# A change to a kernel

A Trainium2 kernel in raw Bass. Each change is traced through the code before it is run; then its result is given, and at the end why.

## The inputs

From the reference program:

~~~python
D_MODEL = 1024
BATCH = 1
SEQ = 256
DEPTH = 2
CHUNK = 64
N_EVEN = (DEPTH + 1) // 2
N_ODD = DEPTH // 2
EPS = 1e-6
NEG_INF = -1e30
HEAD_DIM = 64
A_HEADS = 8
A_KV_HEADS = 2
A_GROUP = A_HEADS // A_KV_HEADS
A_WINDOW = 128
A_WIN_CHUNKS = A_WINDOW // CHUNK
B_HEADS = 8
B_LEFT_CHUNKS = 8
B_MAX_REL = 256
A_Q_W = A_HEADS * HEAD_DIM
A_KV_W = A_KV_HEADS * HEAD_DIM
B_W = B_HEADS * HEAD_DIM
IN_W = A_Q_W + 2 * A_KV_W + 3 * B_W
IN_SPLITS = [A_Q_W, A_Q_W + A_KV_W, A_Q_W + 2 * A_KV_W, A_Q_W + 2 * A_KV_W + B_W, A_Q_W + 2 * A_KV_W + 2 * B_W]
MIX_W = A_Q_W + B_W
C_HEADS = 16
C_Q_LORA = 384
C_KV_LORA = 256
C_NOPE = 64
C_ROPE = 32
C_QK = C_NOPE + C_ROPE
C_V = 64
ROPE_THETA = 10000.0
Q_BLOCK = 128
D_FF = 2816
N_EXPERTS = 8
TOP_K = 2
EXPERT_FF = 3584
kernel_name = "hybrid_chunk_causal_swa_u2_mla_moe"
~~~

The reference program's inputs, by name, type and shape:

~~~text
x: float32 [1, 256, 1024]
ev_attn_norm: float32 [1, 1024]
ev_w_in: float32 [1, 1024, 2304]
ev_a_q_norm: float32 [1, 64]
ev_a_k_norm: float32 [1, 64]
ev_a_sinks: float32 [1, 8]
ev_b_q_norm: float32 [1, 64]
ev_b_k_norm: float32 [1, 64]
ev_b_rel_bias: float32 [1, 8, 513]
ev_w_out: float32 [1, 1024, 1024]
ev_ffn_norm: float32 [1, 1024]
ev_w_gate: float32 [1, 1024, 2816]
ev_w_up: float32 [1, 1024, 2816]
ev_w_down: float32 [1, 2816, 1024]
od_attn_norm: float32 [1, 1024]
od_w_dq: float32 [1, 1024, 384]
od_q_a_norm: float32 [1, 384]
od_w_uq: float32 [1, 384, 1536]
od_w_dkv: float32 [1, 1024, 288]
od_kv_a_norm: float32 [1, 256]
od_w_ukv: float32 [1, 256, 2048]
od_q_norm: float32 [1, 96]
od_k_norm: float32 [1, 96]
od_w_o: float32 [1, 1024, 1024]
od_ffn_norm: float32 [1, 1024]
od_router: float32 [1, 1024, 8]
od_e_gate: float32 [1, 8, 1024, 3584]
od_e_up: float32 [1, 8, 1024, 3584]
od_e_down: float32 [1, 8, 3584, 1024]
~~~

## The kernel

This version passes the check below. Parts that the changes do not touch are left out, as marked.

~~~python
from contextlib import ExitStack
import numpy as np
import concourse.bass as bass
from concourse import mybir
ALU = mybir.AluOpType
ACT = mybir.ActivationFunctionType
AX = mybir.AxisListType
F32 = mybir.dt.float32
F32R = mybir.dt.float32r
I32 = mybir.dt.int32
U32 = mybir.dt.uint32
P = 128
D = 1024
KD = D // P
SEQ = 256
# ... lines 16 to 20 left out
HD = 64
A_HEADS, A_KV, B_HEADS = 8, 2, 8
IN_W = 2304
MAX_REL = 256
C_HEADS, C_NOPE, C_ROPE, C_V = 16, 64, 32, 64
C_QK = C_NOPE + C_ROPE
Q_LORA, KV_LORA = 384, 256
D_FF = 2816
N_EXP = 8
E_FF = 3584
CAP = 128
OVER = 3
SLOTS = N_EXP + OVER
NW = 512
RING = 7
# ... lines 36 to 41 left out
HEADS0 = A_HEADS + B_HEADS
HEADS = HEADS0 + C_HEADS
KBUFS = 4
LANES = 128 + 256
CHUNKS = (2, 2, 2, 1)
ORDER0 = (0, 1, 4, 5, 2, 3, 6, 7, 8, 9, 10, 11, 12, 13, 14, 15)
TILE0 = (0, 1, 0, 1, 2, 3, 2, 3, 4, 4, 5, 5, 6, 6, 7, 7)
TILE_STEP = {0: 0, 1: 1, 4: 2, 5: 3, 8: 4, 10: 5, 12: 6, 14: 7}
STEPS0 = HEADS0 + 5
IN_COLS = ((0, NW), (NW, NW), (2 * NW, NW), (3 * NW, NW // 2), (3 * NW + NW // 2, NW))
# ... lines 52 to 57 stand in the diff
C_TOK = C_ROT + TB * 2 * C_ROPE
C_ALL = C_TOK + TB
G_FWD = {0: 0, 1: KD, 2: 2 * KD, 3: 3 * KD}
G_QA = 4 * KD
G_KVA = G_QA + Q_LORA // P
G_AQ = G_KVA + KV_LORA // P
G_AK, G_BQ, G_BK, G_CQ, G_CK = (G_AQ + i for i in range(1, 6))
G_ALL = G_CK + 1
# ... lines 66 to 82 left out
    for b, at, keys in ((0, 0, P), (1, P, 2 * P)):
# ... lines 84 to 97 left out
def plan(w):
    pieces, quarters = [], []
    def add(stage, src, nk, n, place, kind="", c=0):
        per = 2 if n <= NW else 1
        first = len(quarters)
        for k in ROW_ORDER.get((stage, c), range(0, nk, per)):
            quarters.append((len(pieces), k, min(per, nk - k)))
        pieces.append(dict(stage=stage, src=src, nk=nk, n=n, place=place, kind=kind, c=c, per=per,
                           q0=first, q1=len(quarters)))
    def cols(ap, c0, n):
        return ap[0, :, c0:c0 + n].rearrange("(k p) n -> p k n", p=P)
# ... lines 109 to 112 left out
    place = 3
    chunks = [(c0, min(NW, D_FF - c0)) for c0 in range(0, D_FF, NW)]
    down = lambda c: w["w_down"][0, chunks[c][0]:sum(chunks[c]), :].rearrange("(k p) n -> p k n", p=P)
    for c, (c0, n) in enumerate(chunks):
        for kind, name in (("gate", "w_gate"), ("up", "w_up")):
            add("ffn", cols(w[name], c0, n), KD, n, place % RING, kind, c)
            place += 1
        for d in [c - 1] * (c > 0) + [c] * (c == len(chunks) - 1):
            add("ffn", down(d), chunks[d][1] // P, D, place % RING, "down", d)
            place += 1
    small = [("dq", cols(w["w_dq"], 0, Q_LORA), KD, Q_LORA),
             ("dkv", cols(w["w_dkv"], 0, KV_LORA + C_ROPE), KD, KV_LORA + C_ROPE)]
    small += [("uq", cols(w["w_uq"], j * NW, NW), Q_LORA // P, NW) for j in range(3)]
# ... lines 126 to 133 stand in the diff
    last = len(CHUNKS) - 1
    for c, parts in enumerate(CHUNKS):
        order += [("gate", c, p) for p in range(parts)] + [("up", c, p) for p in range(parts)]
# ... lines 137 to 143 left out
def trunk(nc, a, out):
# ... lines 145 to 148 left out
    pieces, quarters = plan(weights)
# ... lines 150 to 158 left out
    stage_pieces = lambda s: [n for n, p in enumerate(pieces) if p["stage"] == s]
    with ExitStack() as ctx:
        def sb(name, shape, dt=F32):
            return ctx.enter_context(nc.sbuf_tensor(name, shape, dt))
        def sem(name):
            return ctx.enter_context(nc.semaphore(name))
# ... lines 165 to 167 left out
        xres = sb("xres", [P, TB, D])
        h = sb("h", [P, TB, D])
        hT_hi = sb("hT_hi", [P, KD, SEQ], F32R)
        hT_lo = sb("hT_lo", [P, KD, SEQ], F32R)
# ... lines 172 to 179 left out
        g_cols = sb("g_cols", [P, G_ALL])
# ... lines 181 to 194 left out
        ident = cst[:, C_ID:C_ID + P]
        NORM = 66
# ... lines 197 to 204 left out
        qkT = hf[:, 0:1024].rearrange("p (b n) -> p b n", b=2)
# ... lines 206 to 213 left out
        pT = [y[:, 0:LANES], y[:, LANES:2 * LANES], acf[:, LANES:2 * LANES]]
# ... lines 215 to 223 left out
        bank = [ctx.enter_context(nc.psum_tensor(f"bank{i}", [P, NW], F32)) for i in range(8)]
# ... lines 225 to 229 left out
        quarter_used = sem("quarter_used")
# ... lines 231 to 250 left out
        copied_act = sem("copied_act")
        copied_dve = sem("copied_dve")
        x_added = sem("x_added")
# ... lines 254 to 261 left out
        normed_pool = sem("normed_pool")
        braw_loaded = sem("braw_loaded")
        bias_ready = sem("bias_ready")
# ... lines 265 to 270 stand in the diff
        max_ready = sem("max_ready")
        exp_ready = sem("exp_ready")
        p_ready = sem("p_ready")
        p_turned = sem("p_turned")
        pT_ready = sem("pT_ready")
        pv_done = sem("pv_done")
        o_hi = sem("o_hi")
        o_lo = sem("o_lo")
# ... lines 279 to 288 left out
        lin = []
        na = nd = 0
        for s in ("in", "dq", "dkv", "uq", "ukv", "o"):
            for j, n in enumerate(stage_pieces(s)):
                add = s == "o"
                na, nd = na + (not add), nd + (not add)
# ... lines 295 to 298 left out
        stage_lin = lambda s: [(i, c) for i, c in enumerate(lin) if c["stage"] == s]
        def sources(g):
            if g < A_HEADS:
                kvh = g // (A_HEADS // A_KV)
                return (lambda t: proj[:, t, A_Q + g * HD:A_Q + (g + 1) * HD],
                        lambda t: proj[:, t, A_K + kvh * HD:A_K + (kvh + 1) * HD],
                        lambda t: proj[:, t, A_V + kvh * HD:A_V + (kvh + 1) * HD], HD)
            if g < HEADS0:
                b = g - A_HEADS
                return (lambda t: proj[:, t, B_Q + b * HD:B_Q + (b + 1) * HD],
                        lambda t: proj[:, t, B_K + b * HD:B_K + (b + 1) * HD],
                        lambda t: proj[:, t, B_V + b * HD:B_V + (b + 1) * HD], HD)
            c = g - HEADS0
            return (lambda t: qc[:, t, c * C_QK:(c + 1) * C_QK],
                    lambda t: kbuf[:, g % KBUFS, t, :],
                    lambda t: kv[:, t, c * 128 + C_NOPE:(c + 1) * 128], C_QK)
# ... lines 315 to 333 left out
        def in_copy(i, t):
            n = lin[i]["n"]
            dst, src = dest["in"](t, i, n), bank[4 + 2 * (i % 2) + t][:, 0:n]
            if i == 0:
                dst = dst.rearrange("p (g two d) -> p two g d", two=2, d=HD)
                src = src.rearrange("p (two g d) -> p two g d", two=2, d=HD)
# ... lines 340 to 347 left out
        def turns_k(u):
            return u == 0 or u >= A_HEADS // 2
        def gate_bank(c):
# ... lines 351 to 357 stand in the diff
        cnt = sb("cnt", [P, 4, N_EXP])
        ids_f = sb("ids_f", [P, 4])
        ids = sb("ids", [1, 4], I32)
# ... lines 361 to 406 left out
        FACTOR = {"in": (NORM, rinv_ready, 1), "dq": (NORM, rinv_ready, 3), "dkv": (NORM, rinv_ready, 3),
# ... lines 408 to 414 left out
        def _(sp):
# ... lines 416 to 433 left out
            for n, p in enumerate(pieces):
                if n == 0:
                    continue
                if n == 1:
                    for j in range(4):
                        sp.dma_start(ring[:, 1, j * QUARTER:(j + 1) * QUARTER].rearrange("p (k n) -> p k n", k=2),
                                     p["src"][:, 2 * j:2 * j + 2, :])\
                          .then_inc(second_arrived[j] if j < 3 else arrived[p["place"]], 16)
# ... lines 442 to 447 left out
                if before:
                    sp.wait_ge(lo_ready, pieces[before[-1]]["q1"])
                if p["stage"] == "ffn" and p["place"] >= 5 and all(pieces[m]["stage"] != "ffn" for m in before):
                    sp.wait_ge(pv_done, HEADS0)
                if p["stage"] == "ffn" and p["place"] == 2:
                    sp.wait_ge(head_ss, HEAD_SUMS0)
                dst = ring[:, p["place"], 0:p["nk"] * p["n"]].rearrange("p (k n) -> p k n", k=p["nk"])
                sp.dma_start(dst, p["src"]).then_inc(arrived[p["place"]], 16)
            def load(e, i, kind, c, part):
                at = sum(CHUNKS[:c]) * NW
                rows = D // CHUNKS[c]
                if kind == "down":
                    src = a["od_e_down"][0, bass.ds(e, 1), at + part * NW:at + (part + 1) * NW, :].rearrange(
                        "o (k p) n -> p (o k) n", p=P)
                else:
                    src = a["od_e_" + kind][0, bass.ds(e, 1), part * rows:(part + 1) * rows,
                                            at:at + CHUNKS[c] * NW].rearrange("o (k p) n -> p (o k) n", p=P)
                dst = ring[:, i % RING, :].rearrange("p (k n) -> p k n", k=src.shape[1])
                sp.dma_start(dst, src).then_inc(arrived[i % RING], 16)
            for i, (kind, c, part) in enumerate(order):
                if i < RING:
                    before = [m for m in range(len(pieces)) if pieces[m]["place"] == i]
                    sp.wait_ge(lo_ready, pieces[before[-1]]["q1"])
# ... lines 471 to 475 left out
                if i == RING - 1:
                    sp.wait_ge(x_added, X_ADDS[3])
                    sp.dma_start(out[0].rearrange("(t p) d -> p t d", p=P), xres[:, :, :]).then_inc(x_stored, 16)
# ... lines 479 to 485 left out
            with sp.If(over > 0):
                with sp.Fori(0, over) as o:
                    e = sp.value_load(ids[0:1, bass.ds(o, 1)], min_val=0, max_val=N_EXP - 1)
                    for i, (kind, c, part) in enumerate(order):
# ... lines 490 to 495 left out
            sp.wait_ge(x_stored, 16)
        def lat_at(k):
# ... lines 498 to 504 stand in the diff
                    pe.matmul(bank[6][:, :], aT_hi[:, 1, 0:P], aT_hi[:, 1:3, :].rearrange("p a n -> p (a n)"),
                              start=True, stop=True)
            def logits(k):
                pe.wait_ge(hT_lo_ready, 3 * KD + k + 1)
                es = slice(k * N_EXP, (k + 1) * N_EXP)
                return three(bank[4][0:N_EXP, 0:SEQ], aT_hi[:, 0, es], aT_lo[:, 0, es], hT_hi[:, k, :], hT_lo[:, k, :],
                             k == 0, k == KD - 1)
            for k in range(KD // 2):
                logits(k)
            for t in range(TB):
                pe.wait_ge(x_added, X_ADDS[3] - TB + t + 1)
                for k in range(KD // 2, KD):
                    mm = pe.transpose(late_bank(k)[:, t * P:(t + 1) * P], xres[:, t, k * P:(k + 1) * P], ident)
                    if t == TB - 1:
                        mm.then_inc(hT_turned, 1)
            idle_matmuls(3)
            for k in range(KD // 2, KD):
                mm = logits(k)
            mm.then_inc(logits_done, 1)
            pe.wait_ge(logits_copied, 1)
            for t in range(TB):
                mm = pe.transpose(bank[4][:, SEQ + t * N_EXP:SEQ + (t + 1) * N_EXP],
                                  logitsT[:, t * P:(t + 1) * P], ident[0:N_EXP, 0:N_EXP])
            mm.then_inc(logits_done, 1)
# ... lines 529 to 538 left out
            def first_rows():
                pe.wait_ge(h_ready, 2)
                pe.wait_ge(first_hot, 1)
                for k in range(KD):
                    for t in range(TB):
                        mm = pe.matmul(bank[1 + k // 4 * 2][:, (k % 4) * P:(k % 4 + 1) * P],
                                       h[:, t, k * P:(k + 1) * P], oh[:, t, 0:CAP], start=(t == 0), stop=(t == 1))
                    if k % 4 == 3:
                        mm.then_inc(rows_turned, 1)
            def place():
                for t in range(TB):
                    mm = pe.matmul(bank[7][:, 0:3], oh[:, t, 0:CAP], pick_t[:, t, :], start=(t == 0), stop=(t == 1))
                mm.then_inc(placed, 1)
            def turn_rows():
                for k in range(KD):
                    mm = pe.transpose(bank[1 + k // 4 * 2][:, (k % 4) * P:(k % 4 + 1) * P],
                                      he[:, k * P:(k + 1) * P], ident)
                    if k % 4 == 3:
                        mm.then_inc(rows_turned, 1)
            def out(b):
                return bank[b][:, :].rearrange("p (a n) -> p a n", a=4)
            def quarter(s, q):
# ... lines 561 to 574 left out
                mm.then_inc(quarter_used, 1)
# ... lines 576 to 582 left out
            with pe.Fori(0, slots) as s:
                def turn(c):
                    pe.wait_ge(e_hidden, s * NCH + (c + 1))
                    for part in range(CHUNKS[c]):
                        for b in range(4):
                            mm = pe.transpose(bank[6 + part][:, b * P:(b + 1) * P],
                                              y[:, part * NW + b * P:part * NW + (b + 1) * P], ident)
                    mm.then_inc(e_turned, 1)
# ... lines 591 to 617 left out
        def _(pe):
            normed = {stage_pieces(s)[0]: n for n, s in enumerate(("in", "ffn", "dq"))}
            def three(dst, hi, lo, whi, wlo, first, final):
# ... lines 621 to 633 stand in the diff
                            at = (k - k0) * p["n"] + o
                            mm = three(dst(t, o // NW)[:, 0:m], s_hi(k, t), s_lo(k, t),
                                       w_hi[:, q % SPLITS, at:at + m], w_lo[:, q % SPLITS, at:at + m],
# ... lines 637 to 643 stand in the diff
                    return k == 0 and p["c"] == 0, k == p["nk"] - 1 and p["c"] == 1
                if p["kind"] != "down":
                    return k == 0, k == p["nk"] - 1
                lastc = max(x["c"] for x in pieces if x["kind"] == "down")
# ... lines 648 to 653 stand in the diff
                        pe.wait_ge(x_loaded[b // 2], 16)
                    else:
                        pe.wait_ge(x_added, X_ADDS[n] - 2 * TB + TB * (b // 2 + 1))
                    for kk in range(2):
# ... lines 658 to 664 stand in the diff
                pe.wait_ge(copied_dve, of["nd"])
                for k in ks:
                    for t in range(TB):
# ... lines 668 to 673 stand in the diff
                        prev = lin[i - 2]
                        pe.wait_ge(copied_act, prev["na"])
# ... lines 676 to 690 stand in the diff
                    pe.wait_ge(copied_act, lin[i - 2]["na"])
                    pe.wait_ge(copied_dve, lin[i - 2]["nd"])
                product(q, lambda t, half: bank[4 + 2 * (i % 2) + t], sT(hT_hi), sT(hT_lo))
            def out_quarter(q):
                n, k0, _ = quarters[q]
                k = 4 * pieces[n]["c"] + k0
                if k == 0:
                    pe.wait_ge(copied_act, lin[4]["na"])
                    pe.wait_ge(copied_dve, lin[4]["nd"])
                pe.wait_ge(o_lo, max(ORDER0.index(2 * k), ORDER0.index(2 * k + 1)) + 1)
# ... lines 701 to 703 left out
            def heads0():
                for i in range(STEPS0):
                    if i in TILE_STEP:
# ... lines 707 to 709 left out
                        else:
                            pe.wait_ge(qkT_ready, 2 * u)
                        if i == A_HEADS:
                            pe.wait_ge(normed_pool, 1)
                        for t in range(TB):
                            mm = pe.transpose(bank[0][:, t * P:(t + 1) * P], q_pair(u, t), ident)
                        if turns_k(u):
                            for t in range(TB):
                                mm = pe.transpose(bank[0][:, SEQ + t * P:SEQ + (t + 1) * P], k_pair(u, t), ident)
                        mm.then_inc(qk_turned, 2)
                    n = i - 1
                    if 0 <= n < HEADS0:
                        u = TILE0[n]
                        pe.wait_ge(qkT_ready, 2 * u + 2)
# ... lines 724 to 729 left out
                        pe.matmul(bank[1][:, P:LANES], q[:, P:SEQ], k, start=True, stop=True).then_inc(scored, 1)
                    n = i - 4
                    if 0 <= n < HEADS0:
                        pe.wait_ge(p_ready, n + 1)
                        if n:
                            pe.wait_ge(pT_ready, n)
                        for m in range(3):
                            mm = pe.transpose(bank[2][:, m * P:(m + 1) * P], pn[:, n % 2, m * P:(m + 1) * P], ident)
                        mm.then_inc(p_turned, 1)
                    n = i - 5
                    if 0 <= n < HEADS0:
                        pe.wait_ge(pT_ready, n + 1)
                        if n >= 2:
                            pe.wait_ge(o_lo, n - 1)
                        o = o_psum0(n)
                        pe.matmul(o, v_of(n, 0), pT[n % 2][:, 0:SEQ], start=True, stop=False)
                        pe.matmul(o[:, P:SEQ], v_of(n, 1), pT[n % 2][:, SEQ:LANES], start=False, stop=True)\
                          .then_inc(pv_done, 1)
                    for q in SLOT.get(i, ()):
                        if q < pieces[4]["q1"]:
                            in_quarter(q)
                        else:
                            out_quarter(q)
            def attention(g0, g1):
                for i in range(g0, g1 + 5):
                    if i < g1:
                        qs, ks, _, w = sources(i)
                        if i >= HEADS0:
                            pe.wait_ge(k_ready, i - HEADS0 + 1)
                        for j, src in enumerate((qs(0), qs(1), ks(0), ks(1))):
                            mm = pe.transpose(bank[i % 2][0:w, j * P:(j + 1) * P], src, ident)
                        mm.then_inc(qk_turned, 1)
                    j = i - 1
# ... lines 763 to 768 stand in the diff
                        buf = qkT[0:w, j % 2, :]
                        pe.matmul(s[:, 0:P], buf[:, 0:P], buf[:, SEQ:SEQ + P], start=True, stop=True)
# ... lines 771 to 793 stand in the diff
                def turn(c):
                    pe.wait_ge(hidden_ready, c + 1)
                    for b in range(width[c] // P):
                        for t in range(TB):
                            at = (b % 2) * SEQ + t * P
                            mm = pe.transpose(bank[2 * (c % 2) + b // 2][:, at:at + P],
                                              act_t[:, t, b * P:(b + 1) * P], ident)
                    mm.then_inc(hidden_turned, 1)
# ... lines 802 to 827 left out
            pe.transpose(bank[7][:, 0:G_ALL], g_rows[:, :], ident[0:G_ALL, 0:G_ALL]).then_inc(gains_turned, 1)
# ... lines 829 to 838 left out
            turn_norm(2)
            projection("dq", sT(hT_hi), sT(hT_lo))
            projection("dkv", sT(hT_hi), sT(hT_lo))
            pe.wait_ge(lat_lo, 3)
            projection("uq", sT(aT_hi), sT(aT_lo))
            pe.wait_ge(lat_lo, 5)
            projection("ukv", lambda k, t: aT_hi[:, 3 + k, t * P:(t + 1) * P],
# ... lines 846 to 852 stand in the diff
        def experts_act(act, link):
            act.wait_ge(gain_row_loaded, 32)
            act.activation(aT_hi[:, 0, 0:KD * N_EXP], router, ACT.Copy)\
               .then_inc(e_once, 1)
            act.activation(rt[:, 0:1], eps[:, 0:1], ACT.Sqrt)
            def half_squares(half, col):
                act.wait_ge(x_added, X_ADDS[3] - TB + TB * half)
                for t in range(TB):
                    o = act.activation(gsf[:, t * NW:(t + 1) * NW], xres[:, t, half * NW:(half + 1) * NW], ACT.Square,
                                       accum_out=ss[:, col + t:col + t + 1])
                return o
# ... lines 864 to 870 stand in the diff
                if q == 0:
                    act.wait_ge(arrived[0], 16 * (uses[0] + 1))
                act.wait_ge(quarter_used, NQ - (NQ - 1 - q) % SPLITS)
                act.activation(e_hi_at[q], eights(ring[:, 0, q * QUARTER:(q + 1) * QUARTER]), ACT.Copy)\
# ... lines 875 to 882 stand in the diff
            for k in range(KD // 2, KD):
                high(k)
            link(half_squares(1, NORM))
            for t in range(TB):
                o = act.activation(rt[:, NORM + t:NORM + t + 1], ss[:, NORM + t:NORM + t + 1], ACT.Sqrt,
                                   bias=ss[:, 2 + t:3 + t], scale=1.0 / D)
# ... lines 889 to 895 left out
            for t in range(TB):
                o = act.activation(route[:, 13, t:t + 1], route[:, 12, t:t + 1], ACT.Exp,
                                   scale=rinv[:, NORM + t:NORM + t + 1])
            o.then_inc(e_once, 1)
            def take_gathered(first):
                for m in range(2):
                    act.wait_ge(rows_turned, first + m)
# ... lines 903 to 911 left out
            act.activation(cur_pair, next_pair, ACT.Copy).then_inc(gate_taken, 1)
            with act.Fori(0, slots) as s:
                def split(q):
# ... lines 915 to 918 left out
                    act.wait_ge(quarter_used, s * EQ + (NQ + same_place_before(q) + 1))
                    act.activation(e_hi_at[place_of(q)], eights(ring[:, i % RING, j * QUARTER:(j + 1) * QUARTER]),
                                   ACT.Copy).then_inc(hi_ready, 1)
# ... lines 922 to 926 left out
                for i, (kind, c, part) in enumerate(order):
# ... lines 928 to 932 left out
                    if kind == "gate" and whole:
                        act.wait_ge(quarter_used, s * EQ + (NQ + 4 * (i + 1)))
# ... lines 935 to 955 left out
        def _(act):
# ... lines 957 to 962 left out
            def split_to(q1):
                while split[0] < min(q1, NQ):
                    q = split[0]
                    n, k0, kn = quarters[q]
                    p = pieces[n]
                    if n == 0:
                        act.wait_ge(first_arrived[q], 16)
                    elif n == 1 and q - p["q0"] < 3:
                        act.wait_ge(second_arrived[q - p["q0"]], 16)
                    elif n == 1:
                        act.wait_ge(arrived[p["place"]], 16)
                    elif k0 == 0:
                        act.wait_ge(arrived[p["place"]], 16 * (p["turn"] + 1))
                    if q >= SPLITS:
                        act.wait_ge(quarter_used, q - SPLITS + 1)
                    m = kn * p["n"]
                    at = k0 * p["n"]
                    act.activation(w_hi[:, q % SPLITS, 0:m], ring[:, p["place"], at:at + m], ACT.Copy)\
                       .then_inc(hi_ready, 1)
                    split[0] += 1
# ... lines 983 to 1015 left out
            def projection(stage, then=None):
                for i, c in stage_lin(stage):
                    p = pieces[c["piece"]]
                    for q in range(p["q0"], p["q1"]):
                        split_to(q + LEAD)
                    if not c["add"]:
                        act.wait_ge(quarter_used, p["q1"])
                        scale = 1.0
                        if stage in FACTOR:
                            col, ready, n = FACTOR[stage]
                            act.wait_ge(ready, n)
                            scale = rinv[:, col:col + 1]
                        act.activation(dest[stage](0, c["j"], c["n"]), bank[4 + 2 * (i % 2)][:, 0:c["n"]],
                                       ACT.Copy, scale=scale).then_inc(copied_act, 1)
                    if then is not None:
                        then(c["j"], lin[i])
# ... lines 1032 to 1036 left out
            def squares(i):
# ... lines 1038 to 1046 left out
                if i == 2:
                    act.wait_ge(lo_ready, pieces[2]["q1"])
# ... lines 1049 to 1055 left out
            def heads0():
                act.wait_ge(rows_loaded, 48)
                for i in range(STEPS0):
                    if i in TILE_STEP:
                        u = TILE_STEP[i]
                        q_col, k_col = (G_AQ, G_AK) if i < A_HEADS else (G_BQ, G_BK)
                        act.wait_ge(qk_turned, 2 * u + 2)
                        o = act.activation(qT0[:, u % 2, :], bank[0][:, 0:SEQ], ACT.Copy,
                                           scale=g_cols[:, q_col:q_col + 1])
                        if turns_k(u):
                            o = act.activation(kT_of(u), bank[0][:, SEQ:2 * SEQ], ACT.Copy,
                                               scale=g_cols[:, k_col:k_col + 1])
                        o.then_inc(qkT_ready, 2)
# ... lines 1069 to 1082 left out
                    if 0 <= n < HEADS0:
                        act.wait_ge(p_turned, n + 1)
                        act.activation(pT[n % 2], bank[2][:, 0:LANES], ACT.Copy).then_inc(pT_ready, 1)
                    n = i - 5
                    if 0 <= n < HEADS0:
                        act.wait_ge(pv_done, n + 1)
                        act.activation(o_place0(aT_hi, hT_hi, ORDER0[n]), o_psum0(n), ACT.Copy).then_inc(o_hi, 1)
# ... lines 1090 to 1098 left out
                split_to(pieces[stage_pieces("out")[-1]]["q1"] + LEAD - 2)
            def attention(g0, g1):
                act.wait_ge(rows_loaded, 48)
                for i in range(g0, g1 + 5):
                    if i < g1:
                        w = sources(i)[3]
# ... lines 1105 to 1114 stand in the diff
                           .then_inc(head_sqrt, 1)
                    j = i - 2
                    if g0 <= j < g1:
                        act.wait_ge(max_ready, j + 1)
# ... lines 1119 to 1121 left out
                        e = act.activation(sc[j % 3][:, P:LANES], sc[j % 3][:, P:LANES], ACT.Exp, bias=nmax[:, b, 1:2],
                                           accum_out=esum[:, b, 1:2])
                        if j < A_HEADS:
                            e = act.activation(esum[:, b, 2:4], nmax[:, b, 0:2], ACT.Exp,
                                               bias=sinks[:, j:j + 1])
                        e.then_inc(exp_ready, 1)
# ... lines 1128 to 1142 stand in the diff
                    c = p["c"]
                    if p["kind"] == "down" and p["q1"] == pieces[stage_pieces("ffn")[-1]]["q1"]:
                        turned(c)
                    for q in range(p["q0"], p["q1"]):
                        split_to(q + LEAD)
                    if p["kind"] == "gate":
                        act.wait_ge(quarter_used, p["q1"])
                        act.wait_ge(rinv_ready, 2)
                        for t in range(TB):
                            s = act.activation(gs[:, t, 0:p["n"]], bank[gate_bank(c) + t][:, 0:p["n"]], ACT.Silu,
                                               scale=rinv[:, NORM + t:NORM + t + 1])
# ... lines 1154 to 1175 left out
            def lat_high(ks):
                act.wait_ge(lat_turned, 1 if ks[0] == 0 else 2)
                for k in ks:
                    col = G_QA + k
# ... lines 1180 to 1186 left out
            act.wait_ge(copied_dve, of["nd"])
            act.wait_ge(copied_act, of["na"])
            for t in range(TB):
                link(act.activation(hf[:, 0:Q_LORA], lat[:, t, :], ACT.Square, accum_out=ss[:, 2 + t:3 + t]))
            act.activation(rt[:, 2:4], ss[:, 2:4], ACT.Sqrt, bias=eps[:, 0:1], scale=1.0 / Q_LORA).then_inc(lat_ss, 1)
            projection("dkv")
            of = lin[stage_lin("dkv")[-1][0]]
            act.wait_ge(copied_dve, of["nd"])
            act.wait_ge(copied_act, of["na"])
# ... lines 1196 to 1206 left out
            act.wait_ge(copied_dve, lin[stage_lin("uq")[-1][0]]["nd"])
            act.wait_ge(copied_act, lin[stage_lin("uq")[-1][0]]["na"])
            act.activation(hf[:, 0:16 * C_QK], qc[:, 0, :], ACT.Square).then_inc(squared, 1)
            for i, c in stage_lin("ukv"):
                j = c["j"]
                act.wait_ge(quarter_used, first_ukv + j + 1)
                act.activation(kv[:, 0, j * NW:(j + 1) * NW], bank[4 + 2 * (i % 2)][:, :], ACT.Copy,
                               scale=rinv[:, 64:65]).then_inc(copied_act, 1)
                if j == 0:
                    split_to(first_ukv + 4)
                    act.activation(gsf[:, 0:10 * C_QK], qc[:, 1, 0:10 * C_QK], ACT.Square).then_inc(squared, 1)
                    act.activation(y[:, 0:6 * C_QK], qc[:, 1, 10 * C_QK:], ACT.Square).then_inc(squared, 1)
                act.wait_ge(copied_act, c["na"])
                act.wait_ge(copied_dve, c["nd"])
# ... lines 1221 to 1227 left out
                if j == 1:
                    act.wait_ge(head_ss, HEAD_SUMS0 + 2)
                    act.activation(rt[:, 0:40], ss[:, 0:40], ACT.Sqrt, bias=eps[:, 0:1], scale=1.0 / C_QK)\
# ... lines 1231 to 1237 stand in the diff
            heads = [P, C_HEADS, half]
            o = None
            for at in (0, half):
                o = eng.tensor_tensor(turned[:, :, at:at + half], v[:, :, half - at:C_ROPE - at],
                                      table[:, C_ROPE + at:C_ROPE + at + half].unsqueeze(1).to_broadcast(heads),
# ... lines 1243 to 1246 left out
            return eng.tensor_tensor(v, v, turned, ALU.add)
        def experts_dve(dve, projection, split_to, link):
            R = lambda i: route[:, i, :].rearrange("p (t e) -> p t e", e=N_EXP)
# ... lines 1250 to 1256 stand in the diff
            def first_split(q):
                dve.wait_ge(hi_ready, NQ + q + 1)
                dve.tensor_tensor(e_lo_at[q], eights(ring[:, 0, q * QUARTER:(q + 1) * QUARTER]),
                                  e_hi_at[q].bitcast(F32), ALU.subtract).then_inc(lo_ready, 1)
            def gained(half):
                at = slice(half * NW, (half + 1) * NW)
                for t in range(TB):
                    o = dve.tensor_tensor(h[:, t, at], xres[:, t, at], acf[:, at], ALU.mult)
                o.then_inc(h_ready, 1)
            def between(j):
                if j == 0:
# ... lines 1268 to 1272 left out
                    dve.wait_ge(x_added, X_ADDS[3] - TB)
# ... lines 1274 to 1282 left out
            dve.tensor_copy(logitsT, bank[4][0:N_EXP, 0:SEQ]).then_inc(logits_copied, 1)
# ... lines 1284 to 1288 left out
            for n, (src, hot, top) in enumerate(((raw, 2, 10), (R(3), 4, 11))):
                m = route[:, top, 0:TB]
                first = route[:, top, TB:2 * TB]
# ... lines 1292 to 1305 left out
            dve.wait_ge(x_added, X_ADDS[3])
# ... lines 1307 to 1395 left out
        def _(dve):
# ... lines 1397 to 1406 left out
            def split_to(q1):
                while split[0] < min(q1, NQ):
                    q = split[0]
                    n, k0, kn = quarters[q]
                    p = pieces[n]
                    m = kn * p["n"]
                    at = k0 * p["n"]
                    dve.wait_ge(hi_ready, q + 1)
                    dve.tensor_tensor(w_lo[:, q % SPLITS, 0:m], ring[:, p["place"], at:at + m],
                                      w_hi[:, q % SPLITS, 0:m].bitcast(F32), ALU.subtract).then_inc(lo_ready, 1)
                    split[0] += 1
            def norm(n):
# ... lines 1419 to 1425 left out
                for k in range(KD):
# ... lines 1427 to 1430 left out
                    dve.wait_ge(hT_hi_ready, KD * n + 2 * (k // 2) + 2)
# ... lines 1432 to 1439 left out
            def projection(stage, then=None):
                for i, c in stage_lin(stage):
                    p = pieces[c["piece"]]
                    for q in range(p["q0"], p["q1"]):
                        split_to(q + LEAD)
                    dve.wait_ge(quarter_used, p["q1"])
                    if not c["add"]:
                        d, src = dest[stage](1, c["j"], c["n"]), bank[5 + 2 * (i % 2)][:, 0:c["n"]]
                        if stage in FACTOR:
                            col = FACTOR[stage][0] + 1
                            o = dve.tensor_scalar(d, src, rinv[:, col:col + 1], None, ALU.mult)
                        else:
                            o = dve.tensor_copy(d, src)
                        o.then_inc(copied_dve, 1)
                        if then is not None:
                            then(c["j"])
# ... lines 1456 to 1462 stand in the diff
                dve.wait_ge(quarter_used, pieces[i]["q1"])
                dst, src = in_copy(i, 1)
                dve.tensor_scalar(dst, src, rinv[:, NORM + 1:NORM + 2], None, ALU.mult).then_inc(copied_dve, 1)
# ... lines 1466 to 1496 left out
            def heads0():
                dve.wait_ge(rows_loaded, 48)
                link(dve.tensor_scalar(sinks_neg[:, :], sinks[:, :], -1.0, None, ALU.mult))
                for i in range(STEPS0):
# ... lines 1501 to 1550 left out
                    if 0 <= n < HEADS0:
                        g = ORDER0[n]
                        dve.wait_ge(o_hi, n + 1)
                        dve.tensor_tensor(o_place0(aT_lo, hT_lo, g), o_psum0(n),
                                          o_place0(aT_hi, hT_hi, g).bitcast(F32), ALU.subtract).then_inc(o_lo, 1)
# ... lines 1556 to 1563 left out
                for half in range(2):
                    if half == 0:
                        dve.wait_ge(first_half, 1)
                    else:
                        dve.wait_ge(quarter_used, pieces[stage_pieces("out")[-1]]["q1"])
                    for t in range(TB):
                        xs = xres[:, t, half * NW:(half + 1) * NW]
                        dve.tensor_tensor(xs, xs, bank[4 + 2 * t + half][:, :], ALU.add).then_inc(x_added, 1)
            def attention(g0, g1):
                dve.wait_ge(rows_loaded, 48)
                dve.wait_ge(tables_loaded, 16)
                for i in range(g0, g1 + 5):
# ... lines 1576 to 1599 left out
                    if score:
                        dve.wait_ge(dve_step, most)
                        dve.tensor_scalar(nmax[:, j % 2, 0:2], mj, -1.0, None, ALU.mult).then_inc(max_ready, 1)
# ... lines 1603 to 1616 stand in the diff
                for m in range(min(NW, D_FF - c * NW) // (2 * P)):
                    two = lambda b: b[:, 2 * m:2 * m + 2, :].rearrange("p a n -> p (a n)")
# ... lines 1619 to 1621 left out
            def ffn():
                for n in stage_pieces("ffn"):
# ... lines 1624 to 1629 left out
                    if p["kind"] == "up":
                        dve.wait_ge(quarter_used, p["q1"])
# ... lines 1632 to 1639 left out
                for half in range(2):
                    if half == 0:
                        dve.wait_ge(first_half, 2)
                    else:
                        dve.wait_ge(quarter_used, p["q1"])
                    for t in range(TB):
                        xs = xres[:, t, half * NW:(half + 1) * NW]
                        dve.tensor_tensor(xs, xs, bank[4 + 2 * t + half][:, :], ALU.add).then_inc(x_added, 1)
# ... lines 1648 to 1868 left out
~~~

## The check

Each version is built for the chip and then run in the instruction-level simulator with its race detector on. The run must end, and the outputs must be finite and agree with the reference within bounds. A version can fail by a data race, a semaphore race, a deadlock, NaN or inf, wrong values, a read of memory that it has not written, or a refusal by the build. The simulator fills memory that was never written with NaN and refuses most reads of bytes that still belong to an earlier tile.

## Change 1, to the kernel above

~~~diff
--- before.py
+++ after.py
@@ -52,6 +52,10 @@
 IN_FIRST = 16
 SLOT = {0: (16,), 1: (17,), 2: (18,), 3: (19,),
         7: (20,), 9: (21,), 11: (22,), 13: (23,), 15: (24,), 17: (25,), 20: (26, 27)}
+O_ORDER = ((0, 0), (0, 2), (0, 4), (1, 0), (1, 2), (0, 6), (1, 4), (1, 6))
+O_AFTER = 2
+O_TILES = {9: (0,), 12: (1,), 15: (2,), 16: (3,), 17: (4,), 18: (5, 6), 19: (7, 8), 20: (9,)}
+O_SPLIT = {4: 2, 8: 3, 12: 4, 16: 5, 18: 6, 19: 7, 20: 8}
 ROW_ORDER = {("out", 0): (0, 2, 1, 3)}
 A_Q, A_K, A_V, B_Q, B_K, B_V = 0, 512, 640, 768, 1280, 1792
 C_ID, C_TRI, C_IOTA, C_DIST, C_MASK, C_ROT = 0, 128, 256, 384, 768, 1152
@@ -126,8 +130,12 @@
     small += [("ukv", cols(w["w_ukv"], j * NW, NW), KV_LORA // P, NW) for j in range(4)]
     for j, (stage, src, nk, n) in enumerate(small):
         add(stage, src, nk, n, j % 3)
+    first = len(quarters)
+    quarters += [(len(pieces) + j, k, 2) for j, k in O_ORDER]
     for j in range(2):
-        add("o", cols(w["w_o"], j * NW, NW), KD, NW, 3 + j)
+        at = [first + i for i, (c, _) in enumerate(O_ORDER) if c == j]
+        pieces.append(dict(stage="o", src=cols(w["w_o"], j * NW, NW), nk=KD, n=NW, place=3 + j, kind="", c=j, per=2,
+                           q0=at[0], q1=at[-1] + 1))
     return pieces, quarters
 def expert_order():
     order = []
@@ -265,6 +273,7 @@
         k_ready = sem("k_ready")
         qk_turned = sem("qk_turned")
         qkT_ready = sem("qkT_ready")
+        kT_ready = sem("kT_ready")
         scored = sem("scored")
         score_taken = sem("score_taken")
         first_half = sem("first_half")
@@ -351,7 +360,11 @@
             return 2 * (c % 2) if c else 4
         def o_psum(g):
             r = 64 * (g % 2)
-            return bank[6 + g % 2][r:r + 64, 0:SEQ]
+            c = g // 2 % 2 * SEQ
+            return bank[7][r:r + 64, c:c + SEQ]
+        def o_bank(j, t):
+            return bank[4 - 4 * j + t]
+        first_o = pieces[stage_pieces("o")[0]]["q0"]
         route = sb("route", [P, 16, TB * N_EXP])
         pos_t = sb("pos_t", [P, TB, SLOTS + 1])
         gate_t = sb("gate_t", [P, TB, SLOTS + 1])
@@ -498,7 +511,7 @@
             b, half = (k // 2, k % 2) if k < 3 else (2, k - 3)
             return bank[b][:, half * SEQ:(half + 1) * SEQ]
         def late_bank(k):
-            return bank[(k - 2) % 4]
+            return bank[k % 4]
         def experts_pe(pe, three, turn_norm):
             def idle_matmuls(n):
                 for _ in range(n):
@@ -621,13 +634,13 @@
                 pe.matmul(dst, hi, whi, start=first, stop=False)
                 pe.matmul(dst, lo, whi, start=False, stop=False)
                 return pe.matmul(dst, hi, wlo, start=False, stop=final)
-            def product(q, dst, s_hi, s_lo):
+            def product(q, dst, s_hi, s_lo, ks=None):
                 n, k0, kn = quarters[q]
                 p = pieces[n]
                 pe.wait_ge(lo_ready, q + 1)
                 if n in normed:
                     pe.wait_ge(hT_lo_ready, KD * normed[n] + k0 + kn)
-                for k in range(k0, k0 + kn):
+                for k in ks or range(k0, k0 + kn):
                     for o in range(0, p["n"], NW):
                         for t in range(TB):
                             m = min(NW, p["n"] - o)
@@ -637,7 +650,8 @@
                                        *flags(p, k))
                         if q in ROW_ENDS and o == 0 and k + 1 == k0 + kn:
                             mm.then_inc(first_half, 1)
-                mm.then_inc(quarter_used, 1)
+                if ks is None or k0 + kn - 1 in ks:
+                    mm.then_inc(quarter_used, 1)
                 return mm
             def flags(p, k):
                 if p["kind"] == "rows":
@@ -648,6 +662,8 @@
                 return k == 0 and p["c"] == 0, k == p["nk"] - 1 and p["c"] == lastc
             def sT(buf):
                 return lambda k, t: buf[:, k, t * P:(t + 1) * P]
+            def norm_bank(n, b):
+                return bank[b + 2 * (n == 3)]
             def turn_norm(n, banks=range(4)):
                 for b in banks:
                     if n == 0:
@@ -658,7 +674,7 @@
                         for t in range(TB):
                             k = 2 * b + kk
                             at = kk * SEQ + t * P
-                            mm = pe.transpose(bank[b][:, at:at + P], xres[:, t, k * P:(k + 1) * P], ident)
+                            mm = pe.transpose(norm_bank(n, b)[:, at:at + P], xres[:, t, k * P:(k + 1) * P], ident)
                     mm.then_inc(hT_turned, 1)
             def turn_latents(ks, src, of):
                 pe.wait_ge(copied_act, of["na"])
@@ -668,6 +684,14 @@
                         mm = pe.transpose(lat_at(k)[:, t * P:(t + 1) * P],
                                           src[:, t, (k - ks[0]) * P:(k - ks[0] + 1) * P], ident)
                 mm.then_inc(lat_turned, 1)
+            def o_tile(n):
+                j, k0 = O_ORDER[n // 2]
+                k = k0 + n % 2
+                if k == 0:
+                    pe.wait_ge(copied_act, lin[stage_lin("ukv")[-1][0]]["na"])
+                    pe.wait_ge(copied_dve, lin[stage_lin("ukv")[-1][0]]["nd"])
+                pe.wait_ge(o_lo, HEADS0 + 2 * k + 2)
+                product(first_o + n // 2, lambda t, half: o_bank(j, t), sT(hT_hi), sT(hT_lo), (k,))
             def projection(stage, s_hi, s_lo):
                 for i, c in stage_lin(stage):
                     if i >= 2:
@@ -676,15 +700,11 @@
                         pe.wait_ge(copied_dve, prev["nd"])
                     p = pieces[c["piece"]]
                     for q in range(p["q0"], p["q1"]):
-                        if stage == "o":
-                            pe.wait_ge(o_lo, HEADS0 + 2 * (quarters[q][1] + quarters[q][2]))
                         product(q, lambda t, half: bank[4 + 2 * (i % 2) + t], s_hi, s_lo)
                         if stage == "dkv" and q == p["q0"]:
                             turn_latents(range(3), lat, lin[i - 1])
                         if stage == "uq" and c["j"] == 0 and q == p["q1"] - 1:
                             turn_latents(range(3, 5), lkv, lin[i - 1])
-                        if stage == "o" and c["j"] == 1 and q == p["q0"] + 1:
-                            turn_norm(3, (0, 1))
             def in_quarter(q):
                 i = quarters[q][0]
                 if i >= 2 and quarters[q][1] == 0:
@@ -763,6 +783,7 @@
                     if g0 <= j < g1:
                         w = sources(j)[3]
                         pe.wait_ge(qkT_ready, j + 1)
+                        pe.wait_ge(kT_ready, j - HEADS0 + 1)
                         if j >= 2:
                             pe.wait_ge(max_ready, j - 1)
                         s = bank[2 + j % 2]
@@ -771,23 +792,31 @@
                         pe.matmul(s[:, P:LANES], buf[:, P:SEQ], buf[:, SEQ:2 * SEQ], start=True, stop=True)\
                           .then_inc(scored, 1)
                     j = i - 4
+                    if i == g1 + 4:
+                        for n in O_TILES[i - g0]:
+                            o_tile(n)
                     if g0 <= j < g1:
                         pe.wait_ge(p_ready, j + 1)
+                        if j > g0:
+                            pe.wait_ge(pT_ready, j)
                         for m in range(3):
-                            mm = pe.transpose(bank[4 + j % 2][:, m * P:(m + 1) * P],
+                            mm = pe.transpose(bank[6][:, m * P:(m + 1) * P],
                                               pn[:, j % 2, m * P:(m + 1) * P], ident)
                         mm.then_inc(p_turned, 1)
                     j = i - 5
                     if g0 <= j < g1 and j % 2:
                         pe.wait_ge(pT_ready, j + 1)
-                        if j >= 3:
-                            pe.wait_ge(o_lo, j - 1)
+                        if j >= g0 + 5:
+                            pe.wait_ge(o_lo, j - 3)
                         for g in (j - 1, j):
                             pe.matmul(o_psum(g), sources(g)[2](0), pT[g % 3][:, 0:SEQ], start=True, stop=False)
                         for g in (j - 1, j):
                             mm = pe.matmul(o_psum(g)[:, P:SEQ], sources(g)[2](1), pT[g % 3][:, SEQ:LANES],
                                            start=False, stop=True)
                         mm.then_inc(pv_done, 2)
+                    if i < g1 + 4:
+                        for n in O_TILES.get(i - g0, ()):
+                            o_tile(n)
             def ffn():
                 chunks = max(pieces[n]["c"] for n in stage_pieces("ffn")) + 1
                 width = [min(NW, D_FF - c * NW) for c in range(chunks)]
@@ -846,7 +875,10 @@
                        lambda k, t: aT_lo[:, 3 + k, t * P:(t + 1) * P])
             pe.wait_ge(queries_ready, 3)
             attention(HEADS0, HEADS)
-            projection("o", sT(hT_hi), sT(hT_lo))
+            for n in range(max(O_TILES[20]) + 1, 2 * len(O_ORDER)):
+                o_tile(n)
+                if n == 2 * O_ORDER.index((0, 6)) + 1 + O_AFTER:
+                    turn_norm(3, (0, 1))
             experts_pe(pe, three, turn_norm)
         def eights(ap):
             return ap.rearrange("p (a n) -> p a n", a=8)
@@ -864,7 +896,7 @@
             def high(k):
                 late = k >= KD // 2
                 act.wait_ge(hT_turned, 4 * 3 + (k - 1 if late else k // 2 + 1))
-                src = late_bank(k)[:, 0:SEQ] if late else bank[k // 2][:, (k % 2) * SEQ:(k % 2 + 1) * SEQ]
+                src = late_bank(k)[:, 0:SEQ] if late else bank[2 + k // 2][:, (k % 2) * SEQ:(k % 2 + 1) * SEQ]
                 act.activation(hT_hi[:, k, :], src, ACT.Copy,
                                scale=g_cols[:, G_FWD[3] + k:G_FWD[3] + k + 1]).then_inc(hT_hi_ready, 1)
             def first_split(q):
@@ -875,8 +907,10 @@
                    .then_inc(hi_ready, 1)
             link(half_squares(0, 0))
             act.activation(ss[:, 2:2 + TB], ss[:, 0:TB], ACT.Identity, bias=eps[:, 0:1], scale=1.0 / D)
-            act.wait_ge(quarter_used, pieces[stage_pieces("o")[1]]["q0"] + 2)
+            act.wait_ge(quarter_used, first_o + O_ORDER.index((1, 4)))
             for k in range(KD // 2):
+                if k == 2:
+                    act.wait_ge(quarter_used, first_o + O_ORDER.index((1, 2)) + 1)
                 high(k)
             for q in range(AHEAD - 1):
                 first_split(q)
@@ -1105,10 +1139,8 @@
                         q_col, k_col = ((G_AQ, G_AK) if i < A_HEADS else (G_BQ, G_BK) if i < HEADS0
                                         else (G_CQ, G_CK))
                         act.wait_ge(qk_turned, i + 1)
-                        for at, col in ((0, q_col), (SEQ, k_col)):
-                            o = act.activation(qkT[0:w, i % 2, at:at + SEQ], bank[i % 2][0:w, at:at + SEQ],
-                                               ACT.Copy, scale=g_cols[0:w, col:col + 1])
-                        o.then_inc(qkT_ready, 1)
+                        act.activation(qkT[0:w, i % 2, 0:SEQ], bank[i % 2][0:w, 0:SEQ], ACT.Copy,
+                                       scale=g_cols[0:w, q_col:q_col + 1]).then_inc(qkT_ready, 1)
                     if g0 and i == g0 + 1:
                         act.wait_ge(head_ss, HEAD_SUMS0 + 3)
                         act.activation(rt[:, 40:64], ss[:, 40:64], ACT.Sqrt, bias=eps[:, 0:1], scale=1.0 / C_QK)\
@@ -1128,15 +1160,15 @@
                     j = i - 4
                     if g0 <= j < g1:
                         act.wait_ge(p_turned, j + 1)
-                        act.activation(pT[j % 3], bank[4 + j % 2][:, 0:LANES], ACT.Copy)\
+                        act.activation(pT[j % 3], bank[6][:, 0:LANES], ACT.Copy)\
                            .then_inc(pT_ready, 1)
                     j = i - 5
                     if g0 <= j < g1 and j % 2:
                         act.wait_ge(pv_done, j + 1)
                         for g in (j - 1, j):
                             act.activation(o_place(hT_hi, g), o_psum(g), ACT.Copy).then_inc(o_hi, 1)
-                    if g0 and i > g1 + 2:
-                        split_to(pieces[stage_pieces("o")[0]]["q0"] + i - g1 - 1)
+                    if i - g0 in O_SPLIT:
+                        split_to(first_o + O_SPLIT[i - g0])
             def ffn():
                 for n in stage_pieces("ffn"):
                     p = pieces[n]
@@ -1231,7 +1263,6 @@
                        .then_inc(head_sqrt, 1)
             split_to(pieces[stage_pieces("o")[0]]["q0"] + 1)
             attention(HEADS0, HEADS)
-            projection("o")
             experts_act(act, link)
         def rope(eng, v, turned, table, link):
             half = C_ROPE // 2
@@ -1250,7 +1281,7 @@
             def low(k):
                 late = k >= KD // 2
                 dve.wait_ge(hT_hi_ready, KD * 3 + (k + 1 if late else 2 * (k // 2) + 2))
-                src = late_bank(k)[:, 0:SEQ] if late else bank[k // 2][:, (k % 2) * SEQ:(k % 2 + 1) * SEQ]
+                src = late_bank(k)[:, 0:SEQ] if late else bank[2 + k // 2][:, (k % 2) * SEQ:(k % 2 + 1) * SEQ]
                 dve.scalar_tensor_tensor(hT_lo[:, k, :], src,
                                          g_cols[:, G_FWD[3] + k:G_FWD[3] + k + 1], hT_hi[:, k, :].bitcast(F32),
                                          ALU.mult, ALU.subtract).then_inc(hT_lo_ready, 1)
@@ -1456,7 +1487,7 @@
                     else:
                         for t in range(TB):
                             xs = xres[:, t, c["j"] * NW:(c["j"] + 1) * NW]
-                            dve.tensor_tensor(xs, xs, bank[4 + 2 * (i % 2) + t][:, :], ALU.add).then_inc(x_added, 1)
+                            dve.tensor_tensor(xs, xs, o_bank(c["j"], t)[:, :], ALU.add).then_inc(x_added, 1)
                         if then is not None:
                             then(c["j"])
             def in_evict(i):
@@ -1603,14 +1634,18 @@
                     if norm_:
                         dve.tensor_scalar(pn[:, n % 2, P:LANES], sn[:, P:LANES], den[:, n % 2, 1:2], None, ALU.mult)\
                            .then_inc(p_ready, 1)
+                    if i < g1:
+                        dve.wait_ge(qk_turned, i + 1)
+                        dve.tensor_scalar(qkT[0:C_QK, i % 2, SEQ:2 * SEQ], bank[i % 2][0:C_QK, SEQ:2 * SEQ],
+                                          g_cols[0:C_QK, G_CK:G_CK + 1], None, ALU.mult).then_inc(kT_ready, 1)
                     j = i - 5
                     if g0 <= j < g1 and j % 2:
                         for g in (j - 1, j):
                             dve.wait_ge(o_hi, g + 1)
                             dve.tensor_tensor(o_place(hT_lo, g), o_psum(g), o_place(hT_hi, g).bitcast(F32),
                                               ALU.subtract).then_inc(o_lo, 1)
-                    if g0 and i > g1 + 2:
-                        split_to(pieces[stage_pieces("o")[0]]["q0"] + i - g1 - 1)
+                    if i - g0 in O_SPLIT:
+                        split_to(first_o + O_SPLIT[i - g0])
             ffn_chunks = (D_FF + NW - 1) // NW
             def turned(c):
                 dve.wait_ge(aT_hi_ready, c + 1)
~~~

### Trace

**Step 1. Hunks, in order.**
1. Constants `O_ORDER`, `O_AFTER`, `O_TILES`, `O_SPLIT`.
2. `plan`: the eight "o" quarters are interleaved over two pieces.
3. New semaphore `kT_ready`.
4. `o_psum` becomes bank 7, two column halves. `o_bank(j,t)` is 4,5 for j=0 and 0,1 for j=1. `first_o` is new.
5. `late_bank(k)`: `bank[(k - 2) % 4]` becomes `bank[k % 4]`.
6. `product` gets `ks`. `norm_bank` moves norm 3's early turns to banks 2,3.
7. `o_tile` replaces the "o" branch of PE `projection`.
8. PE attention: `kT_ready` wait, P transposes in bank 6, looser `o_lo` wait, tiles interleaved.
9. The PE tail runs tiles 10..15, with `turn_norm(3, (0, 1))` after tile 13.
10. ACT: `high` sources and waits, only Q copied, bank 6, `O_SPLIT`; `projection("o")` removed.
11. DVE: `low` sources, add from `o_bank`, K copy, `O_SPLIT`.

**Step 2. Quarter order.** Tiles 0..5 are j=0, k=0..5. Tiles 6..9 are j=1, k=0..3. Tiles 10,11 are j=0, k=6,7, and 12..15 are j=1, k=4..7. Piece j=0 ends at `q1 = first_o+6`, piece j=1 at `first_o+8`. `quarter_used` rises once per two tiles, at `k0 + kn - 1 in ks`. Each j sees k ascending, so `flags` gives start at 0 and stop at 7. Counts agree.

**Step 3. Are the attention outputs ready for the tiles?** Tile 0 runs at trip 9 and needs `o_lo` 18, produced at trip 6. Tile 4 (trip 17, k=4) needs heads 24,25, produced at trip 14. Tile 5 (trip 18, k=5) needs trip 16. Tiles 10,11 run after the loop, when heads 28..31 have been issued. No cycle appears.

**Step 4. Can the splits deadlock?** `O_SPLIT` reaches +5 at trip 16; tile 8 at trip 19 needs `lo_ready` first_o+5. Trip 20 reaches +8. The value of `SPLITS` is left out. With four buffers, q=first_o+7 needs `quarter_used` first_o+4, given by tile 7 at trip 19. That closes for four buffers.

**Step 5. K copy by DVE.** DVE waits `qk_turned` i+1, writes `qkT[..., SEQ:2*SEQ]` and raises `kT_ready`. PE reads it for head j after `pe.wait_ge(kT_ready, j - HEADS0 + 1)`; for head 16 the value is 1. Buffer reuse: score i-2 is issued at trip i-1, before the transposes of trip i, and matmuls complete in program order. PE's overwrite of `bank[i % 2]` follows the waits for head i-2. Data ordering holds.

However, ACT reads columns 0:256 and DVE columns 256:512 of the same bank on the same partitions, both released by the same `qk_turned`. The Trainium skill's PSUM page says two engines on one bank and quadrant collide, reads against reads included. Nothing orders these two reads. The older `low` waits `2 * (k // 2) + 2` highs before it reads a shared bank, which is exactly this care. This is a bank conflict on its own, if the detector counts two reads.

**Step 6. P transposes in bank 6.** Bank 6 was last filled by ukv, lin index 13, and ACT copies it before its attention instructions. PE has met ACT's later `qkT_ready`, so that read is over. Later trips wait `pT_ready` j. Closed.

**Step 7. `o_psum` in bank 7.** Heads j-1 and j use partitions 0:64 and 64:128, and pairs alternate columns. A start on one pair clears bits of a finished pair only, which is harmless. Does PE write a pair while DVE reads the previous one? At trip 20, j=31 waits `o_lo` 28, so heads 28,29 may still be read. `pT_ready` 32 covers ACT's reads but not DVE's. Tile 9 waits only `o_lo` 24 and `lo_ready` first_o+5. The DVE normalisation offset is left out, so `p_ready` may or may not cover it. Columns differ; it would be a same-bank conflict. This stays open.

**Step 8. Banks 0,1 for j=1.** Tile 6 at trip 18 writes banks 0,1. The last Q/K turns are heads 30,31. PE waited `qkT_ready` 32 and `kT_ready` 16 at trip 16. Closed.

**Step 9. Early norm in banks 2,3.** Scores there were consumed before `p_ready` 32. The xres half 0 read waits for the j=0 adds from banks 4,5. `high(0)` waits `quarter_used` first_o+6, so tiles (1,0) and (1,2), which read `hT_hi` k 0..3, are over. The extra wait at k==2 asks first_o+5 and is already met. Closed.

**Step 10. Late transposes against the j=1 adds.** The second half is added by
`dve.tensor_tensor(xs, xs, o_bank(c["j"], t)[:, :], ALU.add).then_inc(x_added, 1)`:
t=0 reads all of bank 0, then t=1 reads all of bank 1. PE runs
`pe.wait_ge(x_added, X_ADDS[3] - TB + t + 1)` and then, for k=4..7, `pe.transpose(late_bank(k)[:, t * P:(t + 1) * P], ...)`.
With TB=2, trip t=0 waits `X_ADDS[3] - 1`. `X_ADDS[3]` is the full total, as it also guards the store of `xres`. So only the t=0 add is known finished.

On that trip, k=4 goes to bank 0, already read, and k=5 goes to `bank[5 % 4]` = bank 1, columns 0:128. DVE's t=1 add still has to read those columns. PE's transpose overwrites them.

Could another wait close it? The preceding `logits(k)` for k=0..3 waits `hT_lo_ready` 3*KD+4. Those early `low` calls hang on highs that need `quarter_used` first_o+6 and half 0, not half 1. `between(0)`, which runs before the j=1 adds, is their natural place, though its lines are left out. If they came after both adds, the per-t `x_added` wait would serve no purpose. The printed `x_added` count allows trip t=0 to start with bank 1 unread.

Before the change the adds read banks 6,7 for j=1 (lin index 15), while late turns used 0..3. The per-t wait was then enough; moving o's j=1 to banks 0,1 makes it too weak.

**Step 11. Remaining late banks.** k=6,7 go to banks 2,3, whose early contents were consumed before `hT_lo_ready` 3*KD+4. Closed. `high` and `low` both use the new sources consistently.

**Step 12. Weighing.** No deadlock, bad shape or unwritten read was found. Step 10 is a write-after-read on bank 1 between PE and DVE, with the t=1 add issued directly behind the t=0 add that releases PE. Step 5 is an unordered two-engine access to one bank and is met earlier. Both fall in the same class, with the open case of step 7 beside them. The forecast is a data race report.

Verdict before the run: it fails with a data race (chance of passing: 8 in 100).

### Result

The version failed with a data race.

~~~text
PsumBankConflict: PSUM bank conflict (core 0): DVE READ(bank0) and the earlier Activation READ(bank0) both use PSUM bank 0, partitions 0-31, and nothing orders them: the earlier instruction is Activation instruction #311 and engine DVE is only synchronized with Activation instructions through #310.
Prior Instruction I-4447 : ACT Activation wait:S[qk_turned]>=19 out=[dt.float32@h_set:[[2048, 96], [1, 256]]] in=[dt.float32@bank0_set:[[512, 96], [1, 256]], 0, dt.float32@g_cols_set+41:[[43, 96], [1, 1]], 0] func=ActivationFunctionType.Copy  update:S[qkT_ready]++1
Current Instruction I-5887 : DVE TensorScalarPtr wait:S[qk_turned]>=19 out=[dt.float32@h_set+256:[[2048, 96], [1, 256]]] in=[dt.float32@bank0_set+256:[[512, 96], [1, 256]], dt.float32@g_cols_set+42:[[43, 96], [1, 1]]] op0=AluOpType.mult reverse0=False op1=AluOpType.bypass reverse1=False apply_transpose=False is_tensor_scalar_addr=False is_scalar_tensor_tensor=False is_tensor_tensor_scan=False negate_second_output=False  update:S[kT_ready]++1
~~~

## Trying a fix

Step 5 found this: both instructions wait `qk_turned` 19, so head 18 in bank 0, ACT columns 0:256, DVE 256:512. DVE needs `qkT_ready` `i + 1` before its K copy. Steps 7 and 10 leave kindred gaps in bank 7 and bank 1; they are mended too.

~~~diff
--- before.py
+++ after.py
@@ -526,5 +526,5 @@
                 logits(k)
             for t in range(TB):
-                pe.wait_ge(x_added, X_ADDS[3] - TB + t + 1)
+                pe.wait_ge(x_added, X_ADDS[3])
                 for k in range(KD // 2, KD):
                     mm = pe.transpose(late_bank(k)[:, t * P:(t + 1) * P], xres[:, t, k * P:(k + 1) * P], ident)
@@ -807,6 +807,6 @@
                     if g0 <= j < g1 and j % 2:
                         pe.wait_ge(pT_ready, j + 1)
-                        if j >= g0 + 5:
-                            pe.wait_ge(o_lo, j - 3)
+                        if j >= g0 + 3:
+                            pe.wait_ge(o_lo, j - 1)
                         for g in (j - 1, j):
                             pe.matmul(o_psum(g), sources(g)[2](0), pT[g % 3][:, 0:SEQ], start=True, stop=False)
@@ -1637,4 +1637,5 @@
                     if i < g1:
                         dve.wait_ge(qk_turned, i + 1)
+                        dve.wait_ge(qkT_ready, i + 1)
                         dve.tensor_scalar(qkT[0:C_QK, i % 2, SEQ:2 * SEQ], bank[i % 2][0:C_QK, SEQ:2 * SEQ],
                                           g_cols[0:C_QK, G_CK:G_CK + 1], None, ALU.mult).then_inc(kT_ready, 1)
~~~

ACT's Q copy now precedes DVE's K copy in each head. PE enters bank 7 only after DVE has read the previous pair, and bank 1 only after both adds. The two new waits in attention ask for work from the same or earlier trips, so a cycle is unlikely. The risk is a wait in the left-out DVE lines, or another bank conflict that the first one hid. Chance of passing: 77 in 100.

The patched version passed the check.

The run bears out that the `qkT_ready` wait orders the two reads; the other two hunks were not tested alone, so steps 7 and 10 are not proven, and no chip ran it. The patch is a cure. It gives up the overlap of ACT's Q copy with DVE's K copy, the looser `o_lo` wait, and the early t = 0 turns, of which k=5 alone reached the unread bank.

## Why change 1 failed

The deciding rule stands in the Trainium skill's PSUM page: two engines may not use one bank and quadrant unordered, reads against reads included, and disjoint columns do not help. Before change 1 ACT made both copies, so its queue kept them apart. A chip would be harmed as well: the page measured ScalarE-read with VectorE-read on one bank and quadrant as `PSUM_COLLISION`, mostly with wrong data, when they overlap. Why i = 16 and 17 went unreported is not shown.

The trace in hindsight. The forecast was right. Step 5 decided it, and its doubt whether the detector counts two reads is settled by the message.

Step 10's second case was not run to a report. The patched version waits for `X_ADDS[3]` before any late turn; if that is the full count, as the store of `xres` suggests, this closes it whatever the left-out `between(0)` does. Step 10 rested partly on that function and on an inferred `X_ADDS`.

Step 7's open case (`o_lo` 28 at j=31) is unsettled by the results; the patched version waits `o_lo` j - 1 = 30, so the left-out normalisation offset no longer matters there. Step 4 guessed `SPLITS`.

To carry over. When a copy out of PSUM is divided between ScalarE and VectorE, check that the two parts lie in different banks or quadrants or that a wait orders them; disjoint columns and two reads are not enough. When banks are renumbered, recheck every partial wait, such as one per t, against the banks still unread.
